# A change to a kernel

A Trainium2 kernel in Tile. Each change is traced through the code before it is run; then its result is given, and at the end why.

## The inputs

From the reference program:

~~~python
D_MODEL = 1024
BATCH = 1
SEQ = 512
DEPTH = 1
CHUNK = 64
A_HEADS = D_MODEL // 128
A_HEAD_DIM = 64
A_LEFT_CHUNKS = 8
A_BAND = A_LEFT_CHUNKS + 1
A_MAX_REL = 128
B_HEADS = D_MODEL // 128
B_Q_LORA = D_MODEL // 4
B_KV_LORA = D_MODEL // 8
B_NOPE = 64
B_ROPE = 32
B_V_DIM = 64
B_QK_DIM = B_NOPE + B_ROPE
ROPE_THETA = 10000.0
Q_BLOCK = 128
A_WIDTH = A_HEADS * A_HEAD_DIM
B_WIDTH = B_HEADS * B_V_DIM
D_MIX = A_WIDTH + B_WIDTH
IN_COLS = 3 * A_WIDTH + B_Q_LORA + B_KV_LORA + B_ROPE
D_FF = ((8 * D_MODEL // 3 + 127) // 128) * 128
EPS = 1e-6
NEG_INF = -1e30
CONV_WIDTH = D_MODEL // 2
RWKV_WIDTH = D_MODEL - CONV_WIDTH
RWKV_HEAD = 64
RWKV_HEADS = RWKV_WIDTH // RWKV_HEAD
CONV_K = 31
DECAY_LORA = 64
A_LORA = 64
GATE_LORA = 160
D_FF_2 = 2816
FFN_CONV_K = 3
N_RWKV_IN = 3 * RWKV_WIDTH + DECAY_LORA + A_LORA + GATE_LORA
N_IN = 2 * CONV_WIDTH + N_RWKV_IN
RMS_EPS = 1e-6
LN_EPS = 1e-5
LNX_EPS = 64e-5
_drawn_inputs = setup_inputs
def setup_inputs(seed=0):
    out = dict(first_inputs(seed))
    for name, value in second_inputs(seed + 1).items():
        if name != "x":
            out[name + "_2"] = value
    return out
def setup_inputs(seed=0):
    import zlib
    import numpy as np
    out = dict(_drawn_inputs(seed))
    spreads = {}
    factors = {'mix_norm': 4.59,
     'a_q_norm': 8.0,
     'a_k_norm': 8.0,
     'b_q_lat_norm': 8.0,
     'b_kv_lat_norm': 7.97,
     'b_q_nope_norm': 8.0,
     'b_q_rope_norm': 8.0,
     'b_k_nope_norm': 8.0,
     'b_k_rope_norm': 8.0,
     'ffn2_norm': 2.696,
     'mix_pre_g_2': 2.737,
     'mix_post_g_2': 3.769,
     'conv_dw_b_2': 7.093,
     'conv_ln_g_2': 15.96,
     'conv_ln_b_2': 37.096,
     'w2_2': 5.873,
     'k_k_2': 39.82,
     'k_a_2': 3.992,
     'lnx_g_2': 18.68,
     'lnx_b_2': 50.85,
     'ffn_pre_g_2': 2.869,
     'ffn_post_g_2': 4.144,
     'ffn_dw_b_2': 7.506}
    for name, (base, spread) in spreads.items():
        noise = np.random.default_rng([zlib.crc32(name.encode()), seed]).standard_normal(out[name].shape)
        drawn = base * np.exp(spread * noise) if base else spread * noise
        out[name] = __import__('jax').numpy.asarray(drawn.astype(out[name].dtype))
    for name, factor in factors.items():
        out[name] = (out[name] * factor).astype(out[name].dtype)
    return out
~~~

## The kernel

This version passes the check below. Parts that the changes do not touch are left out, as marked.

~~~python
import math
from contextlib import ExitStack, contextmanager
import numpy as np
import concourse.bacc as bacc
import concourse.bass as bass
import concourse.tile as tile
from concourse import mybir
from concourse.bass_utils import run_bass_kernel_spmd
F32 = mybir.dt.float32
F32R = mybir.dt.float32r
U32 = mybir.dt.uint32
AF = mybir.ActivationFunctionType
ALU = mybir.AluOpType
AX = mybir.AxisListType
PSUM = bass.MemoryType.PSUM
P = 128
T = 512
D = 1024
KD = D // P
FF = 2816
MF = FF // P
NH = 8
BIG = 1.0e30
def _cols(v, n=None):
    v = np.asarray(v).reshape(-1)
    k = -(-v.size // P)
    if v.size != k * P:
        v = np.concatenate([v, np.zeros(k * P - v.size, v.dtype)])
    return v.reshape(k, P).T
def _wtiles(w):
    k, m = w.shape
    return np.ascontiguousarray(w.reshape(k // P, P, m // P, P).transpose(2, 1, 0, 3))
# ... lines 33 to 93 left out
    tri = [(same & (i2[:, None] <= i2[None, :])).astype(f), (same & (i2[:, None] < i2[None, :])).astype(f)]
# ... lines 95 to 115 left out
LATE = ("mean256", "mean128", "blkB", "rot", "cos", "sin", "hide", "tri", "masks", "below")
# ... lines 117 to 157 left out
def _spans(parts):
    at, o = {}, 0
    for n, v in parts:
        at[n] = (o, o + v.shape[1])
        o += v.shape[1]
    return at
def pipe(n, *stages):
    out = []
    for t in range(n + len(stages) - 1):
        for s in reversed(range(len(stages))):
            if 0 <= t - s < n:
                cost, f = stages[s]
                out.append((cost, lambda f=f, u=t - s: f(u)))
    return out
def weave(*streams):
    total = [sum(c for c, _ in s) or 1.0 for s in streams]
    done, at = [0.0] * len(streams), [0] * len(streams)
    while True:
        left = [i for i, s in enumerate(streams) if at[i] < len(s)]
        if not left:
            return
        i = min(left, key=lambda i: (done[i] + 0.5 * streams[i][at[i]][0]) / total[i])
        cost, f = streams[i][at[i]]
        at[i] += 1
        done[i] += cost
        f()
class Net:
    def __init__(self, ctx, tc, A, out, vec_at, cst_at, dbg=None):
# ... lines 186 to 189 left out
        pool = lambda n, b=1, **k: ctx.enter_context(tc.tile_pool(name=n, bufs=b, **k))
        self.pc = pool("const")
# ... lines 192 to 194 left out
        self.ps = pool("ps", 8, space=PSUM)
# ... lines 196 to 201 left out
        for k in range(KD):
            t = self.px.tile([P, T], F32, tag=f"x{k}", name=f"x{k}")
            (nc.sync if k % 2 == 0 else nc.scalar).dma_start(t, A["x"][k * P : (k + 1) * P, :])
            self.x.append(t)
        self.vec = self.pc.tile([P, nv], F32, tag="vec", name="vec")
        nc.gpsimd.dma_start(self.vec, A["vec"])
        self.cst = self.pc.tile([P, ncst], F32, tag="cst", name="cst")
        nc.gpsimd.dma_start(self.cst, A["cst"][:, :ncst])
        self.eps = {}
        for e in (0.0, 1e-12, 1e-6, 1e-5, 64e-5):
            t = self.pc.tile([P, 1], F32, tag=f"eps{e}", name="eps")
            nc.vector.memset(t, e)
            self.eps[e] = t
    def v(self, name, j=None, n=1):
        a, b = self.vec_at[name]
        return self.vec[:, a:b] if j is None else self.vec[:, a + j : a + j + n]
    def c(self, name):
        a, b = self.cst_at[name]
        return self.cst[:, a:b]
    def bank(self, dt=F32):
        self.n += 1
        return self.ps.tile([P, T], dt, tag="ps", name=f"ps{self.n}")
    @contextmanager
    def phase(self, name, third=True):
        with self.tc.tile_pool(name=name, bufs=1) as p:
            self.pt = p
            self.slots = self.slots[:2] + ([(p, 2)] if third else [])
            yield p
    def late(self, pool, name, tag):
        a, b = self.cst_at[name]
        t = pool.tile([P, b - a], F32, tag=tag, name=name)
        self.nc.gpsimd.dma_start(t, self.A["cst"][:, a:b])
        return t
    def acc(self):
        self.n += 1
        return self.px.tile([P, T], F32, tag="acc", name=f"acc{self.n}", bufs=3)
    def tmp(self, tag, bufs=2, shape=(P, T), dt=F32):
        self.n += 1
        return self.pt.tile(list(shape), dt, tag=tag, name=f"{tag}{self.n}", bufs=bufs)
    def mm(self, *a, **k):
        self.nc.tensor.matmul(*a, **k)
    def weights(self, src, n, keep=None):
        nc = self.nc
        self.n += 1
        if keep is not None:
            pool, tags = keep
            raw, hi, lo = (
                pool.tile([P, n], dt, tag=t, name=f"{t}_w{self.n}") for t, dt in zip(tags, (F32, F32R, F32R))
# ... lines 250 to 253 left out
        raw, hi, lo = (
            pool.tile([P, D], dt, tag=f"{t}{k}", name=f"{t}_{self.n}") for t, dt in (("raw", F32), ("whi", F32R), ("wlo", F32R))
        )
        return self.split_weights(raw, hi, lo, src, n)
    def split_weights(self, raw, hi, lo, src, n):
        nc = self.nc
        nc.sync.dma_start(raw[:, :n], src)
        nc.scalar.copy(hi[:, :n], raw[:, :n])
        nc.vector.tensor_sub(lo[:, :n], raw[:, :n], hi[:, :n].bitcast(F32))
        return hi, lo
    def halves(self, hi, lo, src):
        self.nc.scalar.copy(hi, src)
        self.nc.vector.tensor_sub(lo, src, hi.bitcast(F32))
    def mm3(self, ps, w, x, start, stop):
        (wh, wl), (xh, xl) = w, x
        self.mm(ps, wh, xh, start=start, stop=False)
        self.mm(ps, wh, xl, start=False, stop=False)
        self.mm(ps, wl, xh, start=False, stop=stop)
    def dense(self, ps, src, x, m=P):
        for _, f in self.dense_steps(lambda: ps, src, x, m=m):
            f()
    def dense_steps(self, bank, src, x, after=None, m=P, split=8):
# ... lines 276 to 291 left out
    def group(self, src, n, x, afters):
        ps = [self.bank() for _ in range(n)]
        nk = len(x)
        for k in range(nk):
            wh, wl = self.weights(src[k], n * P)
            for m in range(n):
                s = slice(m * P, m * P + P)
                self.mm3(ps[m], (wh[:, s], wl[:, s]), x[k], k == 0, k == nk - 1)
        for p, after in zip(ps, afters):
            after(p)
    def add_square(self, acc, x, first, gain=1.0):
        nc = self.nc
        if first:
            nc.scalar.activation(acc, x, AF.Square, scale=gain)
        else:
            self.n += 1
            s = self.px.tile([P, T], F32, tag="sq", name=f"sq{self.n}", bufs=1)
            nc.scalar.activation(s, x, AF.Square, scale=gain)
            nc.vector.tensor_add(acc, acc, s)
    def rstd(self, acc, mat, r, eps=1e-6, rows=P):
        nc = self.nc
        ps = self.bank()
        self.mm(ps[:rows], mat[:rows, :rows], acc[:rows], start=True, stop=True)
        self.nrsqrt(r[:rows], ps[:rows], acc[:rows], eps)
    def nrsqrt(self, r, v, t, eps):
        nc = self.nc
        e = self.eps[eps][: r.shape[0]]
        nc.scalar.activation(r, v, AF.Ln, bias=e)
        nc.scalar.activation(r, r, AF.Exp, scale=-0.5)
        nc.scalar.activation(t, r, AF.Square, scale=math.sqrt(0.5))
        nc.vector.scalar_tensor_tensor(t, v, e, t, op0=ALU.add, op1=ALU.mult)
        nc.vector.scalar_tensor_tensor(r, t, -1.5, r, op0=ALU.add, op1=ALU.mult)
    def log_exp(self):
        self.tc.keep_in_program_order(self.nc.scalar.preload_act_table_set("natural_log_exp_and_others"))
    def gained(self, gain):
        nc = self.nc
        out = []
        for k in range(KD):
            hi = self.px.tile([P, T], F32R, tag=f"xh{k}", name=f"xh{k}_{self.n}")
            lo = self.px.tile([P, T], F32R, tag=f"xl{k}", name=f"xl{k}_{self.n}")
            self.n += 1
            g = gain(k)
            nc.scalar.activation(hi, self.x[k], AF.Copy, scale=g)
            nc.vector.scalar_tensor_tensor(lo, self.x[k], g, hi.bitcast(F32), op0=ALU.mult, op1=ALU.subtract)
            out.append((hi, lo))
        return out
    def stats(self):
        acc = self.acc()
        for k in range(KD):
            self.add_square(acc, self.x[k], k == 0)
        return acc
    def swiglu(self, acc, gname, gu, down, new2=None, side=()):
# ... lines 344 to 346 left out
        with self.phase("h", False) as ph:
# ... lines 348 to 351 left out
            for m in range(MF):
# ... lines 353 to 361 left out
                hi = ph.tile([P, T], F32R, tag=f"hh{m}", name=f"hh{m}_{self.n}")
                lo = ph.tile([P, T], F32R, tag=f"hl{m}", name=f"hl{m}_{self.n}")
# ... lines 364 to 378 left out
    def attention(self, acc):
        nc, A = self.nc, self.A
        new = self.acc()
        with self.phase("att", False) as pa:
            tile_ = lambda shape, tag, dt=F32, bufs=1: pa.tile(list(shape), dt, tag=tag, name=f"{tag}_{self._n()}", bufs=bufs)
# ... lines 384 to 387 left out
            def token_stats():
                ps = self.bank()
                for i in range(4):
                    self.mm(ps[:, i : i + 1], acc[:, i * P : (i + 1) * P], self.c("mean")[:, 0:1], start=True, stop=True)
                nc.vector.tensor_copy(rt[:, 4:8], ps[:, :4])
                self.nrsqrt(rt[:, 0:4], rt[:, 4:8], rt[:, 8:12], 1e-6)
                nc.vector.tensor_scalar_mul(rt[:, 0:4], rt[:, 0:4], -1.0)
                self.rstd(acc, self.c("mean"), r)
# ... lines 396 to 401 left out
            R = slice(64, 96)
            def norm_head(src, sq, gain, out, mat, rows):
                rr = self.tmp("rr")
                self.rstd(sq, mat, rr, rows=rows)
                nc.vector.scalar_tensor_tensor(out, src[:rows], gain[:rows], rr[:rows], op0=ALU.mult, op1=ALU.mult)
            def squared(src, rows=P):
                sq = self.tmp("sqa", 4)
                nc.scalar.activation(sq[:rows], src[:rows], AF.Square)
                return sq
            def rotate(x, out):
                ps = self.bank()
                self.mm(ps[:96], rot[:96, :96], x[:96], start=True, stop=True)
                t = self.tmp("hn", 1)
                nc.vector.tensor_mul(t[R], ps[R], sin[R])
                nc.vector.tensor_mul(out, x[R], cos[R])
                nc.vector.tensor_add(out, out, t[R])
            lat, sqs = {}, {}
            def lat_done(j):
                def f(ps):
                    lat[j] = tile_([P, T], f"kb{4 + j}")
                    nc.vector.tensor_mul(lat[j], ps, r)
                    if j == 1:
                        self.add_square(sqs[0], lat[1], False)
                    else:
                        sqs[j] = squared(lat[j])
                return f
            def latent(js, mat, gname, tags):
                rr = self.tmp("rr")
                self.rstd(sqs[js[0]], mat, rr)
                o = []
                for j, t in enumerate(js):
                    t = lat[t]
                    nc.vector.scalar_tensor_tensor(t, t, self.v(gname, j), rr, op0=ALU.mult, op1=ALU.mult)
                    hi, lo = (tile_([P, T], tags[2 * j + n], F32R) for n in range(2))
                    self.halves(hi, lo, t)
                    o.append((hi, lo))
                return o
# ... lines 439 to 459 left out
            def b_key(h):
                ps = self.bank()
                s = slice(h % 4 * P, (h % 4 + 1) * P)
                self.mm3(ps, [w[:, s] for w in st["wk", h // 4]], st["ck"][0], True, True)
                kb[h] = ps, squared(ps, 64)
            def b_key_norm(h):
                ps, sq = kb[h]
                kb[h] = t = tile_([P, T], f"kb{h}")
                norm_head(ps, sq, gq[:, 2:3], t[:64], blkB, 64)
                nc.scalar.copy(t[R], kr[R])
            def b_query(h):
                if h % 4 == 0:
                    st["wq"] = self.weights(A["w_uq"][h // 4], 768, (pa, ("wr", "wqh", "wql")))
                ps = self.bank()
                for k in range(2):
                    s = slice(k * 384 + h % 4 * 96, k * 384 + h % 4 * 96 + 96)
                    self.mm3(ps[:96], [w[:, s] for w in st["wq"]], st["cq"][k], k == 0, k == 1)
                qb[h] = ps, squared(ps, 96)
            def b_query_norm(h):
                ps, sq = qb[h]
                qb[h] = t = tile_([P, T], f"qb{h}")
                norm_head(ps, sq, gq[:, 1:2], t[:96], blkB, 96)
# ... lines 482 to 496 left out
            def a_done(j):
                def f(ps):
                    qka[j] = tile_([P, T], f"qa{j}")
                    nc.vector.tensor_mul(qka[j], ps, r)
                    sqs["a", j] = squared(qka[j])
                return f
            def a_norm(j):
                t = qka[j]
                norm_head(t, sqs["a", j], gq[:, 0:1] if j < 4 else self.v("ak"), t, self.c("blkm"), P)
# ... lines 506 to 509 left out
            def key_rot():
                rotate(st["kp"], kr[R])
            def key_rope():
                st["kp"] = lat[3]
                norm_head(lat[3], sqs[3], self.v("bk"), lat[3][:96], blkB, 96)
            def set_ck():
                st["ck"] = latent([2], mean128, "kvlat", ["pt4", "pt5"])
            def set_cq():
                st["cq"] = latent([0, 1], mean256, "qlat", ["pt0", "pt1", "pt2", "pt3"])
            l3, l2, l0, l1 = (lats(j) for j in (3, 2, 0, 1))
            weave(
                l3[:1] + one(1.0, token_stats) + l3[1:] + l2 + one(0.9, key_rope) + l0 + one(0.9, set_ck)
                + one(0.9, key_rot) + l1
            )
            weave(
                [(2.6, lambda k=k: a_values(k)) for k in range(8)] + a_proj,
                one(2.6, b_values) + one(0.9, set_cq)
                + pipe(NH, (0.65, b_key), (0.86, b_key_norm))
                + pipe(NH, (1.3, b_query), (0.86, b_query_norm), (0.86, lambda h: rotate(qb[h], qb[h][R]))),
            )
            a_norm(7)
            os_ = []
            for j in range(8):
                hi = self.px.tile([P, T], F32R, tag=f"xh{j}", name=f"oh{j}")
                lo = self.px.tile([P, T], F32R, tag=f"xl{j}", name=f"ol{j}")
# ... lines 535 to 537 left out
            def scores(u):
# ... lines 539 to 549 left out
                for i in range(4):
# ... lines 551 to 557 left out
                    )
                    nc.scalar.activation(e[:, :n], e[:, :n], AF.Exp, bias=mx[:, 0:1], scale=-1.0, accum_out=mx[:, 1:2])
                    nc.vector.reciprocal(mx[:, 2:3], mx[:, 1:2])
                    nc.vector.tensor_scalar_mul(e[:, :n], e[:, :n], mx[:, 2:3])
            def transposes(u):
                pts[u] = [tile_([P, T], f"pt{4 * (u % 2) + j}") for j in range(4)]
                e = dict(es)
                for j in range(4):
                    ps = self.bank()
                    for i in range(j, 4):
                        nc.tensor.transpose(ps[:, i * P : (i + 1) * P], e[i][:, j * P : (j + 1) * P], self.c("ident"))
                    nc.scalar.copy(pts[u][j][:, j * P :], ps[:, j * P :])
            def values(u):
                h = u % NH
                f, rows = h // 2, slice((h % 2) * 64, (h % 2) * 64 + 64)
                v = (vb if u < NH else va)[:, :, f * P : (f + 1) * P]
                po = self.bank()
                for j in range(4):
                    self.mm(po[:, j * P :], v[:, j, :], pts[u][j][:, j * P :], start=j == 0, stop=j == 3)
                hi, lo = os_[4 + f if u < NH else f]
                self.halves(hi[rows], lo[rows], po[rows])
            weave(pipe(2 * NH, (2.1, scores), (1.1, transposes), (2.1, values)))
            for m in range(KD):
                ps = self.bank()
                self.dense(ps, A["w_out"][m], os_[4:] + os_[:4])
                nc.vector.tensor_add(self.x[m], self.x[m], ps)
                self.add_square(new, self.x[m], m == 0)
        return new
    def modulation(self):
        nc, A = self.nc, self.A
        pm = self.px
        sc = self.pc.tile([P, KD], F32, tag="silu_c", name="silu_c")
        self.mod = self.pc.tile([P, 48], F32, tag="mod", name="mod")
        st = {}
        def start():
            nc.scalar.activation(sc, self.v("c"), AF.Silu)
        def rows(g, k):
            raw = self.pt.tile([P, D], F32, tag="ada", name=f"ada{g}_{k}", bufs=2)
            nc.gpsimd.dma_start(raw, A["ada_w"][g, k])
            if k == 0:
                st[g] = self.pt.tile([P, D], F32, tag="adas", name=f"adas{g}")
                nc.vector.tensor_scalar_mul(st[g], raw, sc[:, 0:1])
            else:
                nc.vector.scalar_tensor_tensor(st[g], raw, sc[:, k : k + 1], st[g], op0=ALU.mult, op1=ALU.add)
        def total(g):
            ps = self.bank()
            for j in range(8):
                self.mm(ps[:, j : j + 1], st[g][:, j * P : (j + 1) * P], self.c("ones")[:, 0:1], start=True, stop=True)
            o = slice(g * 8, g * 8 + 8)
            nc.vector.tensor_add(self.mod[:, o], ps[:, :8], self.v("ada_b")[:, o])
# ... lines 608 to 611 left out
    def columns(self, n):
        self.n += 1
        return self.pc.tile([P, n], F32, tag=f"col{self.n}", name=f"col{self.n}")
    def mixer(self, acc1, acc2, stop):
# ... lines 616 to 627 left out
        nc.vector.scalar_tensor_tensor(ngt, self.mod[:, 16:24], -1.0, self.v("mpost"), op0=ALU.mult, op1=ALU.mult)
        dp = self.pd
        dB = dp.tile([P, 32, 64], F32, tag="dB", name="dB")
        dT = dp.tile([4, 32, 32, 32], F32, tag="dT", name="dT")
        dX = dp.tile([4, 32, 32, 32], F32, tag="dX", name="dX")
        dY = dp.tile([KD, P, T], F32, tag="dY", name="dY")
        C = math.exp(-0.5)
        item = lambda c, f, *a: [(c, lambda: f(*a))]
        HR = lambda h: slice((h % 2) * 64, (h % 2) * 64 + 64)
        xt_ = lambda k: self.px.tile([P, T], F32, tag=f"x{k}", name=f"x{k}_{self._n()}")
        with self.tc.tile_pool(name="mix", bufs=1) as pb:
            keep = lambda shape, tag, dt=F32: pb.tile(list(shape), dt, tag=tag, name=f"{tag}_{self._n()}")
            ra = [keep([P, 2, T], f"ra{f}") for f in range(4)]
            kb = [keep([P, 2, T], f"kb{f}") for f in range(4)]
            bv = [keep([P, T], f"bv{f}") for f in range(4)]
            us = [keep([P, T + 30], f"u{j}") for j in range(4)]
            gd = [keep([P, T], f"gd{j}") for j in range(2)]
            pc = keep([P, 4, 8], "pc")
            vt = keep([P, 4, T], "vt")
            syy = keep([P, T], "syy")
            cv, solved = {}, []
            def conv(j, t):
                w, src = self.v("dww", j * 31 + t), us[j][:, t : t + T]
                if t == 0:
                    cv[j] = xt_(4 + j)
                    with self.tc.issue_after(solved[0]):
                        nc.vector.tensor_scalar(cv[j], src, w, self.v("dwb", j), op0=ALU.mult, op1=ALU.add)
                else:
                    nc.vector.scalar_tensor_tensor(cv[j], src, w, cv[j], op0=ALU.mult, op1=ALU.add)
            taps = lambda j: [(0.65, lambda t=t: conv(j, t)) for t in range(31)]
            with self.phase("mixa", False) as pa:
                tile_ = lambda shape, tag, dt=F32, bufs=1: pa.tile(list(shape), dt, tag=tag, name=f"{tag}_{self._n()}", bufs=bufs)
                tri = self.late(pa, "tri", "tri")
                below = self.late(pa, "below", "below")
                self.log_exp()
# ... lines 663 to 675 left out
                self.nrsqrt(rr, ps, t1, 1e-12)
                xs = self.modulated(fgs, rr, 0, lambda: tile_([P, T], "rf", bufs=2))
                def residual():
                    r1, t = tile_([P, T], "m"), tile_([P, T], "rn")
                    self.rstd(acc1, self.c("mean"), r1)
                    ps = self.bank()
                    self.mm(ps, self.c("mean"), acc2, start=True, stop=True)
                    nc.scalar.activation(t, r1, AF.Square)
                    nc.vector.tensor_mul(syy, t, ps)
                    for k in range(KD):
                        y = self.x[k]
                        nc.vector.scalar_tensor_tensor(y, y, nfg[:, k : k + 1], r1, op0=ALU.mult, op1=ALU.mult)
                        nc.gpsimd.dma_start(dY[k], y)
                def shifted(j, out):
                    def f(ps):
                        mu = self.v("mu", j)
                        nc.scalar.activation(out, ps, AF.Copy, scale=mu1[:, j : j + 1])
                        nc.vector.scalar_tensor_tensor(
                            out[:, 1:], ps[:, : T - 1], mu, out[:, 1:], op0=ALU.mult, op1=ALU.add
                        )
                    return f
                def dense(j, after):
                    return self.dense_steps(self.bank, A["w_in2"][j - 6], xs, after, split=4)
                st = {}
                kf, af = [None] * 4, [None] * 4
                stok = [tile_([P, T], f"s{i}") for i in range(4)]
                def rates(i):
                    if i == 0:
                        nc.scalar.activation(wt[:64], wa[:64], AF.Tanh)
                    ps = self.bank()
                    self.mm(ps, wt[:65, i * P : (i + 1) * P], w2[:65], start=True, stop=True)
                    nc.scalar.activation(stok[i], ps, AF.Sigmoid)
                def gates(f):
                    ps = self.bank()
                    self.mm(ps, a2[64:, f * P : (f + 1) * P], wa[64:], start=True, stop=True)
                    af[f] = xt_(4 + f)
                    nc.scalar.activation(af[f], ps, AF.Sigmoid, bias=self.v("a0", f))
                def keynorm(f):
                    sq = tile_([P, T], "sq", bufs=2)
                    nc.scalar.activation(sq, kf[f], AF.Square, scale=self.v("kk", f))
                    ps = self.bank()
                    self.mm(ps, self.c("blk"), sq, start=True, stop=True)
                    m = tile_([P, T], "m")
                    nc.vector.tensor_scalar_max(m, ps, 1e-24)
                    rn = tile_([P, T], "rn")
                    self.nrsqrt(rn, m, sq, 0.0)
                    kk = tile_([P, T], "kk", bufs=2)
                    nc.vector.scalar_tensor_tensor(kk, kf[f], nkk[:, f : f + 1], rn, op0=ALU.mult, op1=ALU.mult)
                    st["kk", f] = kk
                def decay(f, g):
                    fs = slice(f * P, (f + 1) * P)
                    if g == 0:
                        st["dec", f] = [tile_([P, T], n, bufs=2) for n in ("dp", "dm", "di")]
                    ex = st["dec", f]
                    ps = self.bank()
                    for i in range(2):
                        self.mm(ps[:, i * 256 : i * 256 + 256], stok[2 * g + i][:, fs], tri, start=True, stop=True)
                    v = ps.rearrange("p (i n t) -> p i n t", i=2, n=2)
                    for e, n, sgn in ((0, 0, -C), (1, 1, -C), (2, 0, C)):
                        o = ex[e][:, g * 256 : g * 256 + 256].rearrange("p (i t) -> p i t", i=2)
                        nc.scalar.activation(o, v[:, :, n, :], AF.Exp, scale=sgn)
                    if g == 1:
                        nc.scalar.copy(pc[:, f, :], ex[0].rearrange("p (c t) -> p c t", c=8)[:, :, 63])
                def products(f):
                    dp_, dm, di = st["dec", f]
                    kk, a, k = st["kk", f], af[f], kf[f]
                    nc.vector.tensor_mul(ra[f][:, 1, :], kk, dm)
                    nc.vector.scalar_tensor_tensor(kk, a, -1.0, kk, op0=ALU.mult, op1=ALU.mult)
                    nc.vector.tensor_mul(kb[f][:, 1, :], kk, di)
                    nc.vector.tensor_scalar(a, a, self.v("ka", f), ka1[:, f : f + 1], op0=ALU.mult, op1=ALU.add)
                    nc.vector.tensor_mul(k, k, a)
                    nc.vector.tensor_mul(kb[f][:, 0, :], k, di)
                def lower(f):
                    b = tile_([P, 8, 64], "B", bufs=2)
                    for hh in range(2):
                        R = slice(hh * 64, hh * 64 + 64)
                        ps = self.bank()
                        for c in range(8):
                            ct, q = slice(c * 64, c * 64 + 64), c % 2 * 64
                            o = ps[q : q + 64, c // 2 * 64 : c // 2 * 64 + 64]
                            self.mm(o, ra[f][R, 1, ct], kb[f][R, 1, ct], start=True, stop=True)
                        bc = below.unsqueeze(1).broadcast_to([P, 4, 64])
                        pv = ps[:, :256].rearrange("p (i s) -> p i s", i=4)
                        nc.vector.tensor_mul(b[:, hh * 4 : hh * 4 + 4, :], pv, bc)
                    nc.sync.dma_start(dB[:, f * 8 : f * 8 + 8, :], b)
                def reads(f):
                    rf = st["r", f]
                    s = tile_([P, T], "sq", bufs=2)
                    nc.vector.scalar_tensor_tensor(s, rf, self.v("rk", f), kf[f], op0=ALU.mult, op1=ALU.mult)
                    ps = self.bank()
                    self.mm(ps, self.c("blk"), s, start=True, stop=True)
                    nc.vector.tensor_mul(ra[f][:, 0, :], rf, st["dec", f][0])
                    nc.scalar.copy(bv[f], ps)
                def solve_start():
                    st["Bs"] = b = tile_([P, 32, 32], "Bs")
                    for g in range(4):
                        G, c = slice(g * 32, g * 32 + 32), g % 2 * 32
                        nc.sync.dma_start(b[G], dB[G, :, c : c + 32].rearrange("r u c -> u r c"))
                    st["Ts"] = t = tile_([P, 32, 32], "Ts")
                    nc.gpsimd.memset(t, 0.0)
                    nc.gpsimd.memset(t.rearrange("p r c -> p (r c)")[:, ::33], 1.0)
                def solve_step(i):
                    b, t = st["Bs"], st["Ts"]
                    n, c = 31 - i, i + 1
                    tm = tile_([P, 256], "Tm")
                    o = tm[:, : n * c].rearrange("p (r c) -> p r c", r=n)
                    nc.vector.tensor_mul(
                        o, b[:, i + 1 :, i : i + 1].broadcast_to([P, n, c]), t[:, i : i + 1, :c].broadcast_to([P, n, c])
                    )
                    ins = nc.vector.tensor_add(t[:, i + 1 :, :c], t[:, i + 1 :, :c], o)
                    if i == 30:
                        solved.append(ins.ins)
                def solve_end():
                    t = st["Ts"]
                    x = tile_([P, 32, 32], "Bs")
                    nc.scalar.copy(x, t.rearrange("p r c -> p c r"))
                    nc.sync.dma_start(dT.rearrange("b u r c -> (b u) r c"), t)
                    nc.sync.dma_start(dX.rearrange("b u r c -> (b u) r c"), x)
                def k_done(f):
                    def g(ps):
                        kf[f] = xt_(f)
                        shifted(1 + f, kf[f])(ps)
                    return g
                def r_done(f):
                    def g(ps):
                        st["r", f] = tile_([P, T], f"r{f}")
                        shifted(5 + f, st["r", f])(ps)
                    return g
                def v_done(f):
                    def g(ps):
                        st["v", f] = tile_([P, T], "rf", bufs=2)
                        shifted(9 + f, st["v", f])(ps)
                    return g
                def v_turn(f):
                    v = st["v", f]
                    ps = self.bank()
                    for i in range(4):
                        nc.tensor.transpose(ps[:, i * P : (i + 1) * P], v[:, i * P : (i + 1) * P], self.c("ident"))
                    nc.scalar.copy(vt[:, :, f * P : (f + 1) * P], ps.rearrange("p (i c) -> p i c", i=4))
                    nc.vector.tensor_mul(bv[f], bv[f], v)
                def u_done(j):
                    def g(ps):
                        nc.scalar.copy(us[j][:, 30:], ps)
                    return g
                def ug_done(j):
                    def g(ps):
                        s = tile_([P, T], "sq", bufs=2)
                        nc.scalar.activation(s, ps, AF.Sigmoid)
                        nc.vector.tensor_mul(us[j][:, 30:], us[j][:, 30:], s)
                    return g
                def gd_done(j):
                    def g(ps):
                        shifted(13 + j, gd[j])(ps)
                        nc.scalar.activation(gd[j], gd[j], AF.Sigmoid)
                    return g
                self.group(A["w_in2k"], 6, xs, [shifted(0, wa)] + [k_done(f) for f in range(4)] + [r_done(0)])
                chain = lambda f: (
                    item(0.9, keynorm, f) + item(0.9, decay, f, 0) + item(0.9, decay, f, 1) + item(0.1, products, f)
                    + item(1.8, lower, f) + item(0.9, reads, f)
                )
                uv = lambda j: dense(15 + j, u_done(j)) + dense(19 + j, ug_done(j))
                rv = lambda f: dense(9 + f, v_done(f))
                weave(
                    dense(6, r_done(1)) + dense(7, r_done(2)) + dense(8, r_done(3)) + uv(0),
                    item(0.1, residual) + sum([item(0.9, rates, i) + item(0.9, gates, i) for i in range(4)], []) + chain(0),
                )
                weave(uv(1) + uv(2), chain(1) + chain(2) + chain(3))
                weave(
                    uv(3) + sum([rv(f) + item(0.5, v_turn, f) for f in range(4)], [])
                    + dense(13, gd_done(0)) + dense(14, gd_done(1)),
                    item(0.4, solve_start) + sum([item(0.4, solve_step, i) for i in range(31)], []) + item(1, solve_end),
                )
            conv_rest = taps(0) + taps(1) + taps(2) + taps(3)
            return self.scan(ra, kb, bv, vt, gd, pc, syy, cv, conv_rest, (ncg, nlg, ngt), (dB, dT, dX, dY), stop)
    def modulated(self, g, r, at, scratch):
        nc = self.nc
        out = []
        for k in range(KD):
            hi = self.px.tile([P, T], F32R, tag=f"xh{k}", name=f"xh{k}_{self._n()}")
            lo = self.px.tile([P, T], F32R, tag=f"xl{k}", name=f"xl{k}_{self._n()}")
            t, sh = scratch(), self.mod[:, at + k : at + k + 1]
            nc.vector.scalar_tensor_tensor(t, self.x[k], g[:, k : k + 1], r, op0=ALU.mult, op1=ALU.mult)
            nc.scalar.activation(hi, t, AF.Identity, bias=sh)
            nc.vector.scalar_tensor_tensor(lo, t, sh, hi.bitcast(F32), op0=ALU.add, op1=ALU.subtract)
            out.append((hi, lo))
        return out
    def scan(self, ra, kb, bv, vt, gd, pc, syy, cv, conv_rest, gains, scratch, stop):
        nc, A = self.nc, self.A
        ncg, nlg, ngt = gains
        dB, dT, dX, dY = scratch
        item = lambda c, f, *a: [(c, lambda: f(*a))]
        HR = lambda h: slice((h % 2) * 64, (h % 2) * 64 + 64)
        CR = lambda c: slice((c % 2) * 64, (c % 2) * 64 + 64)
        HS = lambda h: slice(h * 64, h * 64 + 64)
        with self.phase("mixb", False) as pa:
            tile_ = lambda shape, tag, dt=F32, bufs=1: pa.tile(list(shape), dt, tag=tag, name=f"{tag}_{self._n()}", bufs=bufs)
            xt_ = lambda k: self.px.tile([P, T], F32, tag=f"x{k}", name=f"x{k}_{self._n()}")
# ... lines 873 to 881 left out
            for q in range(2):
                R = slice(q * 64, q * 64 + 64)
                nc.vector.tensor_copy(pcm[R, :, :, q], pc[R].rearrange("p f c -> p c f"))
            os_ = []
            for j in range(8):
                hi = self.px.tile([P, T], F32R, tag=f"xh{j}", name=f"oh{j}_{self._n()}")
                lo = self.px.tile([P, T], F32R, tag=f"xl{j}", name=f"ol{j}_{self._n()}")
                os_.append((hi, lo))
            st = {}
            def conv_mean():
                ps = self.bank()
                for j in range(4):
                    self.mm(ps, self.c("mean512"), cv[j], start=j == 0, stop=j == 3)
                for j in range(4):
                    nc.vector.tensor_sub(cv[j], cv[j], ps)
            def conv_rstd():
                ps = self.bank()
                sq = None
                for j in range(4):
                    sq = tile_([P, T], "ys", bufs=2)
                    nc.scalar.activation(sq, cv[j], AF.Square)
                    self.mm(ps, self.c("mean512"), sq, start=j == 0, stop=j == 3)
                st["cr"] = tile_([P, T], "yr", bufs=2)
                self.nrsqrt(st["cr"], ps, sq, 1e-5)
            def conv_out(j):
                t = cv[j]
                nc.vector.scalar_tensor_tensor(t, t, ncg[:, j : j + 1], st["cr"], op0=ALU.mult, op1=ALU.mult)
                nc.scalar.activation(t, t, AF.Silu, bias=self.v("clb", j))
                self.halves(*os_[j], t)
            def load(i):
                u = lambda d: d.rearrange("t (h i) s -> t h i s", i=4)[:, :, i, :]
                for q in range(2):
                    r = slice(64 * q + 32, 64 * q + 64)
                    nc.sync.dma_start(bo[r, :, :32], u(dB)[r, :, :32])
                for t, d in ((tt, dT), (xt, dX)):
                    for g in range(4):
                        c = g % 2 * 32
                        src = d[g].rearrange("(h i) r c -> r h i c", i=4)[:, :, i, :]
                        nc.sync.dma_start(t[g * 32 : g * 32 + 32, :, c : c + 32], src)
            def turn(i, n, tag):
                ps = self.bank()
                for f in range(4):
                    nc.tensor.transpose(ps[:, f * P : (f + 1) * P], kb[f][:, n, i * P : (i + 1) * P], self.c("ident"))
                st[tag, i] = t = tile_([P, T], tag, bufs=2)
                nc.scalar.copy(t, ps)
            def scores(i, n):
                ps = self.bank()
                sc = tile_([P, 2, 192], f"sc{n}", bufs=2)
                for m in range(2):
                    h = n % 2 + 4 * (n // 2) + 2 * m
                    f, R = h // 2, HR(h)
                    for c in (2 * i, 2 * i + 1):
                        ct, o = slice(c * 64, c * 64 + 64), ps[CR(c), m * 192 : m * 192 + 192]
                        self.mm(o[:, :128].rearrange("p (n t) -> p n t", n=2), kb[f][R, 0, ct], ra[f][R, :, ct], start=True, stop=True)
                        self.mm(o[:, 128:], kb[f][R, 1, ct], ra[f][R, 0, ct], start=True, stop=True)
                    st["sc", i, h] = sc[:, m]
                nc.vector.tensor_mul(sc.rearrange("p m t -> p (m t)"), ps[:, :384], masks)
            def inverse1(i):
                ps = self.bank()
                for h in range(NH):
                    for R in (slice(0, 64), slice(64, 128)):
                        self.mm(ps[R, HS(h)], bo[R, h, :], xt[R, h, :], start=True, stop=True)
                st["z", i] = z = tile_([P, T], "z")
                nc.scalar.copy(z, ps)
            def inverse2(i):
                ps = self.bank()
                for h in range(NH):
                    for R in (slice(0, 64), slice(64, 128)):
                        self.mm(ps[R, HS(h)], tt[R, h, :], st["z", i][R, HS(h)], start=True, stop=True)
                st["x64", i] = x = tile_([P, T], "x64", bufs=2)
                nc.vector.tensor_add(x, xt.rearrange("p h t -> p (h t)"), ps)
            def step1(c):
# ... lines 954 to 960 left out
                if c:
                    for f in range(4):
                        a = ra[f][:, 1, c * 64 : c * 64 + 64]
                        self.mm(ps[R, f * P : (f + 1) * P], a, st["S", c][:, f], start=False, stop=f == 3, skip_group_check=True)
                nc.scalar.copy(st["z1", i][R], ps[R])
            def step2(c):
                i, R = c // 2, CR(c)
                ps = self.bank()
                for h in range(NH):
                    self.mm(ps[R, HS(h)], st["x64", i][R, HS(h)], st["z1", i][R, HS(h)], start=True, stop=True)
                nc.scalar.copy(st["un", i][R], ps[R])
            def step3(c):
                i, R = c // 2, CR(c)
# ... lines 974 to 976 left out
                for n, x in (("kt", vt[R, i]), ("bt", st["un", i][R])):
                    for f in range(4):
                        fs = slice(f * P, (f + 1) * P)
                        self.mm(ps[:, fs], st[n, i][R, fs], x[:, fs], start=n == "kt" and f == 0, stop=n == "bt" and f == 3, skip_group_check=True)
                S = tile_([P, 4, P], "S", bufs=4)
                pv = ps.rearrange("p (f i) -> p f i", f=4)
# ... lines 983 to 990 left out
            def read(c):
# ... lines 992 to 994 left out
                for h in range(NH):
# ... lines 996 to 998 left out
                    if c:
                        self.mm(o, st["S", c][:, f, HR(h)], ra[f][:, 0, ct], start=False, stop=False)
                    self.mm(o, st["un", i][R, HS(h)], sc[R, 128:], start=False, stop=True)
                if c % 2 == 0:
                    st["y", i] = tile_([P, 4, P], "y", bufs=2)
                nc.scalar.copy(st["y", i][:, :, R], ps[:, :256].rearrange("p (f t) -> p f t", f=4))
            def norm1(i):
                y = st["y", i].rearrange("p f t -> p (f t)")
                ps = self.bank()
                self.mm(ps, self.c("blkm"), y, start=True, stop=True)
                nc.vector.tensor_sub(y, y, ps)
                st["sq", i] = sq = tile_([P, T], "ys", bufs=2)
                nc.scalar.activation(sq, y, AF.Square)
            def norm2(i):
                y4, sq = st["y", i], st["sq", i]
                rr = tile_([P, T], "yr", bufs=2)
                self.rstd(sq, self.c("blkm"), rr, 64e-5)
                y = y4.rearrange("p f t -> p (f t)")
                nc.vector.tensor_mul(y, y, rr)
            def norm3(i):
                y4, ti = st["y", i], slice(i * P, (i + 1) * P)
                pg = self.bank()
                for f in range(4):
                    fs = slice(f * P, (f + 1) * P)
                    self.mm(pg[:, fs], g2[:, fs], gd[0][:, ti], start=True, stop=False)
                    self.mm(pg[:, fs], g2b[:, fs], gd[1][:32, ti], start=False, stop=True)
                for f in range(4):
                    fs, y = slice(f * P, (f + 1) * P), y4[:, f, :]
                    nc.vector.scalar_tensor_tensor(y, y, nlg[:, f : f + 1], bv[f][:, ti], op0=ALU.mult, op1=ALU.add)
                    nc.vector.scalar_tensor_tensor(y, y, self.v("lnxb", f), pg[:, fs], op0=ALU.add, op1=ALU.mult)
                    self.halves(os_[4 + f][0][:, ti], os_[4 + f][1][:, ti], y)
            self.log_exp()
            prep = lambda i: (
                item(0.1, load, i) + item(0.5, turn, i, 0, "kt") + item(0.5, turn, i, 1, "bt")
                + sum([item(1.3, scores, i, n) for n in range(4)], []) + item(1.7, inverse1, i) + item(1.7, inverse2, i)
            )
            seq = lambda i: sum([item(1.7, step1, c) + item(0.9, step2, c) + item(1.7, step3, c) for c in (2 * i, 2 * i + 1)], [])
            post = lambda i: (
                item(2.6, read, 2 * i) + item(2.6, read, 2 * i + 1) + item(0.9, norm1, i) + item(0.9, norm2, i) + item(1.8, norm3, i)
            )
            n = len(conv_rest)
            cut = lambda a: conv_rest[n * a // 5 : n * (a + 1) // 5]
            weave(prep(0), cut(0))
            for i in range(4):
                weave(seq(i), prep(i + 1) if i < 3 else item(3.4, conv_mean) + item(3.4, conv_rstd), post(i - 1) if i else [], cut(i + 1) if i < 3 else [])
                if i == 2:
                    weave(cut(4))
            weave(post(3), sum([item(1, conv_out, j) for j in range(4)], []))
            if stop == "mix":
                for j in range(8):
# ... lines 1049 to 1054 left out
            def out_done(m):
                def g(ps):
                    t = xt_(m)
                    first = m == 0
                    self.add_square(sums[0], ps, first)
                    nc.scalar.activation(t, ps, AF.Copy, scale=ngt[:, m : m + 1])
                    self.add_square(sums[2], t, first)
                    if first:
                        nc.vector.tensor_mul(sums[1], t, ys[m])
                    else:
                        p = tile_([P, T], "ys", bufs=2)
                        nc.vector.tensor_mul(p, t, ys[m])
                        nc.vector.tensor_add(sums[1], sums[1], p)
                    ms.append(t)
# ... lines 1069 to 1073 left out
            for m in range(KD):
                weave(self.dense_steps(self.bank, A["w_out2"][m], os_, out_done(m)))
            r, r4, t = (tile_([P, T], n, bufs=2) for n in ("yr", "yr", "y"))
            self.rstd(sums[0], self.c("mean"), r)
# ... lines 1078 to 1091 left out
    def conv_ffn(self):
# ... lines 1093 to 1097 left out
        with self.phase("h2", False) as ph:
            tile_ = lambda shape, tag, dt=F32, bufs=1: ph.tile(list(shape), dt, tag=tag, name=f"{tag}_{self._n()}", bufs=bufs)
            xs = self.modulated(gs, self.r4, 24, lambda: tile_([P, T], "zg", bufs=3))
            hs, zs = {}, {}
            def taps(j):
                def g(ps):
                    m = j // 2 + MF * (j % 2)
                    w = lambda n: self.v("fdw", m * 3 + n)
                    z = tile_([P, T], "zg" if j % 2 == 0 else "zv", bufs=3 if j % 2 == 0 else 2)
                    nc.scalar.activation(z, ps, AF.Identity, bias=self.v("fdb", m), scale=w(2))
                    for n in (1, 2):
                        nc.vector.scalar_tensor_tensor(z[:, n:], ps[:, : T - n], w(2 - n), z[:, n:], op0=ALU.mult, op1=ALU.add)
                    zs[j] = z
                    if j % 2 == 0:
                        nc.scalar.activation(z, z, AF.Silu)
                        return
                    nc.vector.tensor_mul(z, z, zs[j - 1])
                    hi = tile_([P, T], f"hh{j // 2}", F32R)
                    lo = tile_([P, T], f"hl{j // 2}", F32R)
                    self.halves(hi, lo, z)
                    hs[j // 2] = (hi, lo)
                return g
# ... lines 1120 to 1124 left out
            def down_done(m):
                def g(ps):
                    self.add_square(acc, ps, m == 0)
                    t = self.px.tile([P, T], F32, tag=f"xh{m}", name=f"f{m}_{self._n()}")
                    nc.scalar.activation(t, ps, AF.Copy, scale=ngt[:, m : m + 1])
                    fs.append(t)
                return g
# ... lines 1132 to 1140 left out
    def _n(self):
        self.n += 1
        return self.n
    def dump(self):
        for k in range(KD):
            (self.nc.sync if k % 2 == 0 else self.nc.scalar).dma_start(self.out[k * P : (k + 1) * P, :], self.x[k])
    def run(self, stop=None):
        A = self.A
# ... lines 1149 to 1164 left out
def build(nc, shapes, inputs_like, stop=None):
    A = {n: nc.dram_tensor("in_" + n, s, F32, kind="ExternalInput").ap() for n, s in shapes.items()}
    out = nc.dram_tensor("out_0", (D, T), F32, kind="ExternalOutput").ap()
    with tile.TileContext(nc) as tc, ExitStack() as ctx:
        Net(ctx, tc, A, out, _spans(_vectors(inputs_like)), _spans(_constants())).run(stop)
def kernel(**inputs):
    inputs = {n: np.asarray(v) for n, v in inputs.items()}
    arrays = _arrays(inputs)
    nc = bacc.Bacc("TRN2", target_bir_lowering=False, num_devices=1)
    build(nc, {n: a.shape for n, a in arrays.items()}, inputs)
    r = run_bass_kernel_spmd(nc, [{"in_" + n: a for n, a in arrays.items()}], core_ids=[0])
    return np.ascontiguousarray(r.results[0]["out_0"].T)[None]
~~~

## The check

Each version is built for the chip and then run in the instruction-level simulator with its race detector on. The run must end, and the outputs must be finite and agree with the reference within bounds. A version can fail by a data race, a semaphore race, a deadlock, NaN or inf, wrong values, a read of memory that it has not written, or a refusal by the build. The simulator fills memory that was never written with NaN and refuses most reads of bytes that still belong to an earlier tile. Tile gives a tile its slot at its first write; tiles of one tag take their slots in the order in which the code first writes them, while other ready work may be reordered; a deadlock over slots is found when the kernel is built. The race detector takes semaphore waits and drains, with what follows from them, as order. Queue order serves between TensorE's matmuls and transposes, except in the row-tile case below; on another engine it does not order a compute instruction's write after an earlier compute instruction's read, whatever the distance. It also counts as data races, when nothing orders them, two engines on one PSUM bank and 32-partition quadrant, reads included; two matmuls from different row tiles of one tiling mode into one bank and quadrant; and two Pool instructions in which different Q7 cores both read or both write the same 16 partitions, the cores being counted from each operand's start partition. A wait on an engine's compute instruction covers its earlier compute instructions. Most reads of SBUF or PSUM bytes last written under another tensor's name are refused, padding included.

## Change 1, to the kernel above

~~~diff
--- before.py
+++ after.py
@@ -722,20 +722,18 @@
                     kk = tile_([P, T], "kk", bufs=2)
                     nc.vector.scalar_tensor_tensor(kk, kf[f], nkk[:, f : f + 1], rn, op0=ALU.mult, op1=ALU.mult)
                     st["kk", f] = kk
-                def decay(f, g):
+                def decay(f):
                     fs = slice(f * P, (f + 1) * P)
-                    if g == 0:
-                        st["dec", f] = [tile_([P, T], n, bufs=2) for n in ("dp", "dm", "di")]
-                    ex = st["dec", f]
-                    ps = self.bank()
-                    for i in range(2):
-                        self.mm(ps[:, i * 256 : i * 256 + 256], stok[2 * g + i][:, fs], tri, start=True, stop=True)
-                    v = ps.rearrange("p (i n t) -> p i n t", i=2, n=2)
-                    for e, n, sgn in ((0, 0, -C), (1, 1, -C), (2, 0, C)):
-                        o = ex[e][:, g * 256 : g * 256 + 256].rearrange("p (i t) -> p i t", i=2)
-                        nc.scalar.activation(o, v[:, :, n, :], AF.Exp, scale=sgn)
-                    if g == 1:
-                        nc.scalar.copy(pc[:, f, :], ex[0].rearrange("p (c t) -> p c t", c=8)[:, :, 63])
+                    st["dec", f] = ex = [tile_([P, T], n, bufs=2) for n in ("dp", "dm", "di")]
+                    for g in range(2):
+                        ps = self.bank()
+                        for i in range(2):
+                            self.mm(ps[:, i * 256 : i * 256 + 256], stok[2 * g + i][:, fs], tri, start=True, stop=True)
+                        v = ps.rearrange("p (i n t) -> p i n t", i=2, n=2)
+                        for e, n, sgn in ((0, 0, -C), (1, 1, -C), (2, 0, C)):
+                            o = ex[e][:, g * 256 : g * 256 + 256].rearrange("p (i t) -> p i t", i=2)
+                            nc.scalar.activation(o, v[:, :, n, :], AF.Exp, scale=sgn)
+                    nc.scalar.copy(pc[:, f, :], ex[0].rearrange("p (c t) -> p c t", c=8)[:, :, 63])
                 def products(f):
                     dp_, dm, di = st["dec", f]
                     kk, a, k = st["kk", f], af[f], kf[f]
@@ -745,6 +743,7 @@
                     nc.vector.tensor_scalar(a, a, self.v("ka", f), ka1[:, f : f + 1], op0=ALU.mult, op1=ALU.add)
                     nc.vector.tensor_mul(k, k, a)
                     nc.vector.tensor_mul(kb[f][:, 0, :], k, di)
+                    nc.vector.tensor_mul(ra[f][:, 0, :], st["r", f], dp_)
                 def lower(f):
                     b = tile_([P, 8, 64], "B", bufs=2)
                     for hh in range(2):
@@ -764,7 +763,6 @@
                     nc.vector.scalar_tensor_tensor(s, rf, self.v("rk", f), kf[f], op0=ALU.mult, op1=ALU.mult)
                     ps = self.bank()
                     self.mm(ps, self.c("blk"), s, start=True, stop=True)
-                    nc.vector.tensor_mul(ra[f][:, 0, :], rf, st["dec", f][0])
                     nc.scalar.copy(bv[f], ps)
                 def solve_start():
                     st["Bs"] = b = tile_([P, 32, 32], "Bs")
@@ -829,20 +827,18 @@
                         nc.scalar.activation(gd[j], gd[j], AF.Sigmoid)
                     return g
                 self.group(A["w_in2k"], 6, xs, [shifted(0, wa)] + [k_done(f) for f in range(4)] + [r_done(0)])
-                chain = lambda f: (
-                    item(0.9, keynorm, f) + item(0.9, decay, f, 0) + item(0.9, decay, f, 1) + item(0.1, products, f)
-                    + item(1.8, lower, f) + item(0.9, reads, f)
+                chain = pipe(
+                    4, (0.9, keynorm), (1.8, decay), (0.1, products), (1.8, lower), (0.9, reads)
                 )
                 uv = lambda j: dense(15 + j, u_done(j)) + dense(19 + j, ug_done(j))
                 rv = lambda f: dense(9 + f, v_done(f))
                 weave(
-                    dense(6, r_done(1)) + dense(7, r_done(2)) + dense(8, r_done(3)) + uv(0),
-                    item(0.1, residual) + sum([item(0.9, rates, i) + item(0.9, gates, i) for i in range(4)], []) + chain(0),
+                    dense(6, r_done(1)) + dense(7, r_done(2)) + dense(8, r_done(3))
+                    + sum([rv(f) + item(0.5, v_turn, f) for f in range(4)], []),
+                    item(0.1, residual) + sum([item(0.9, rates, i) + item(0.9, gates, i) for i in range(4)], []) + chain,
                 )
-                weave(uv(1) + uv(2), chain(1) + chain(2) + chain(3))
                 weave(
-                    uv(3) + sum([rv(f) + item(0.5, v_turn, f) for f in range(4)], [])
-                    + dense(13, gd_done(0)) + dense(14, gd_done(1)),
+                    uv(0) + uv(1) + uv(2) + uv(3) + dense(13, gd_done(0)) + dense(14, gd_done(1)),
                     item(0.4, solve_start) + sum([item(0.4, solve_step, i) for i in range(31)], []) + item(1, solve_end),
                 )
             conv_rest = taps(0) + taps(1) + taps(2) + taps(3)
~~~

### Trace

1. The hunks in order.
   - `decay(f, g)` becomes `decay(f)`. It allocates dp, dm and di (bufs=2), takes two PSUM banks in a loop over g, runs six Exp writes and one copy into `pc[:, f, :]`.
   - `products(f)` gains `nc.vector.tensor_mul(ra[f][:, 0, :], st["r", f], dp_)`, and `reads(f)` loses the same product.
   - `chain` changes from a per-f list to `pipe(4, keynorm, decay, products, lower, reads)`.
   - The first weave now pairs the r denses, then `rv(f)` and `v_turn(f)` for f = 0..3, with residual, rates, gates and the whole chain.
   - The middle weave goes, and all four `uv` join the gd denses beside the solve. Tags touched include rf, kk, sq, m, rn, dp/dm/di, B, bv, ra, vt, ps.

2. `decay`. For g=0 the matmuls use `stok[0]`, `stok[1]`; for g=1 `stok[2]`, `stok[3]`, as before. Outputs cover columns 0:256, then 256:512. The final copy reads columns 63, 127, ..., 511 of `ex[0]`, all written by both passes. Each half is 256 fp32, so one bank holds the two halves at 2 KiB. The operands and engines are unchanged. The four `rates` items precede the chain in their stream, so all of `stok` is written first.

3. The pipe order. `for s in reversed(range(len(stages)))` gives:
   - t=0: keynorm(0)
   - t=1: decay(0), keynorm(1)
   - t=2: products(0), decay(1), keynorm(2)
   - t=3: lower(0), products(1), decay(2), keynorm(3)
   - t=4: reads(0), lower(1), products(2), decay(3)
   - t=5: reads(1), lower(2), products(3)
   - t=6: reads(2), lower(3)
   - t=7: reads(3)

4. Do the two slots of dp/dm/di suffice? decay(2) is the third allocation, at t=3. The last reader of decay(0)'s tiles is products(0) at t=2, since `reads` no longer takes `st["dec", f][0]`. decay(3) at t=4 follows products(1) at t=3. With the product moved, the two slots are enough.

5. kk, also two slots: keynorm(2) at t=2 is written in code after products(0) of the same t, because the later stage comes first. keynorm(3) follows products(1) at t=3. m and rn (one slot each) are dead by the end of each keynorm. sq is used only inside one item. B is released by its DMA to `dB`. None of these needs a tile freed by later code.

6. The new operand `st["r", f]` in `products`: could the key be missing? r_done(0) runs in `self.group`, before the weave. The others come from dense(6), dense(7), dense(8). Let one dense cost c (the lines of `dense_steps` are left out). Stream A totals 7c + 4·0.5 = 7c + 2. Stream B totals 0.1 + 4·1.8 + 4·5.5 = 29.3. r_done(1), (2), (3) end at c, 2c, 3c of 7c + 2, hence below 1/7, 2/7, 3/7.
   - products(1): B has done 15.5, key 15.55/29.3 = 0.531
   - products(2): 21.05/29.3 = 0.718
   - products(3): 25.65/29.3 = 0.875
   
   Each exceeds its bound, so the r tile exists when its product is traced. Both tensor inputs are full SBUF tiles starting at partition 0, legal for VectorE.

7. `lower(f)` reads `ra[f][R, 1, ct]` and `kb[f][R, 1, ct]`, both written in products(f) one trip earlier. `reads(f)` reads `kf[f]` after `nc.vector.tensor_mul(k, k, a)`, as it did before. Those relations survive the pipe.

8. The moved `v_turn(f)`. It ends with `nc.vector.tensor_mul(bv[f], bv[f], v)`. Who writes `bv[f]` first? Only `reads(f)`, by `nc.scalar.copy(bv[f], ps)`; the tile itself is made by `keep([P, T], f"bv{f}")`, which writes nothing. Formerly every chain was woven in the first two weaves and every `v_turn` in the third, so all four writes came first. Now `v_turn` is in stream A and `reads` in stream B of one weave, and `weave` looks only at costs.

9. The key is `(done[i] + 0.5 * cost) / total[i]`, and the smaller key goes first.
   - v_turn(0): before it lie 3 r denses and rv(0), so 4c. Key = (4c + 0.25)/(7c + 2).
   - reads(0): before it lie 7.3 for the opening items, then 0.9, 2.7, 2.8 and 4.6 for t=0..3, making 18.3. Key = (18.3 + 0.45)/29.3 = 0.640.
   
   With c near 5.2 (24 matmuls at the rate of `b_key`'s three for 0.65), v_turn(0) has key 21.05/38.4 = 0.548. Does the unseen cost matter? (4c + 0.25)/(7c + 2) rises with c toward 4/7 = 0.571, never reaching 0.640. The dense calls here all have the same split, so one c serves them all, however each is divided into steps.

10. When reads(0) becomes head of B, A still runs every item with a key below 0.640, v_turn(0) among them. So v_turn(0) is emitted before reads(0) for any c. At c = 5.2, v_turn(1) has key 26.75/38.4 = 0.697 against reads(1) at 23.35/29.3 = 0.797, and v_turn(2) 32.45/38.4 = 0.845 against 26.15/29.3 = 0.892. v_turn(3), 0.9935, comes after reads(3), 0.985. Three of the four f are in the wrong order.

11. Does Tile repair the order? Dependencies follow the traced order of accesses: with v_turn(0) first, its read of bv0 has no earlier writer, and the later copy in `reads(0)` merely waits for it. The tensor_mul both reads and first writes bv0, so the read falls on bytes never written under that name: NaN fill, or bytes of a tile from a pool already closed. The printed lines contain no memset of bv. The lines left out around 663 to 675 are not seen, but even an initialisation there would leave the order wrong: the later copy would replace the product, and v would be lost from `bv[f]`.

12. Remaining places. rf has two slots: v_done(2) needs v_turn(0) done, and the code puts it earlier in the same stream, so no cycle over slots appears. `vt` is written only by `v_turn` and read in `scan`. The moved `uv` writes `us[j][:, 30:]`, read by conv in `scan`, after the last weave. `solve_start` reads `dB` after all four `lower` DMAs were traced in the first weave. These moves stand.

13. Weighing. The pipe, the slots and the r operand hold. The read of `bv[0]` in v_turn(0) precedes its writer on every weave the costs permit, which makes it certain. It should be met as a read of memory nobody has written, ahead of the NaN or wrong values that would follow from it. The forecast is failure by G.

Verdict before the run: it reads memory that it has not written, or goes out of bounds (chance of passing: 3 in 100).

### Result

The version read memory that it had not written, or went out of bounds.

~~~text
RuntimeError: Attempt to read data for sbuf tensor bv0_950_7458 (id: 1151) accessed memory that's potentially conflicting with
  - hl3_782_5227 (line 363, 
~~~

## Trying a fix

Steps 8 to 11 already found this fault. The refused read of `bv0_950_7458` is the product in `v_turn(0)`, traced before `reads(0)`; its bytes still belong to `hl3_782_5227`. The repair must hold in either order, since step 10 has f = 3 the other way.

~~~diff
--- before.py
+++ after.py
@@ -758,4 +758,10 @@
                         nc.vector.tensor_mul(b[:, hh * 4 : hh * 4 + 4, :], pv, bc)
                     nc.sync.dma_start(dB[:, f * 8 : f * 8 + 8, :], b)
+                def bonus(f, x):
+                    if ("bonus", f) in st:
+                        nc.vector.tensor_mul(bv[f], bv[f], x)
+                    else:
+                        nc.scalar.copy(bv[f], x)
+                        st["bonus", f] = True
                 def reads(f):
                     rf = st["r", f]
@@ -764,5 +770,5 @@
                     ps = self.bank()
                     self.mm(ps, self.c("blk"), s, start=True, stop=True)
-                    nc.scalar.copy(bv[f], ps)
+                    bonus(f, ps)
                 def solve_start():
                     st["Bs"] = b = tile_([P, 32, 32], "Bs")
@@ -811,5 +817,5 @@
                         nc.tensor.transpose(ps[:, i * P : (i + 1) * P], v[:, i * P : (i + 1) * P], self.c("ident"))
                     nc.scalar.copy(vt[:, :, f * P : (f + 1) * P], ps.rearrange("p (i c) -> p i c", i=4))
-                    nc.vector.tensor_mul(bv[f], bv[f], v)
+                    bonus(f, v)
                 def u_done(j):
                     def g(ps):
~~~

Whichever of `reads(f)` and `v_turn(f)` is traced first now copies its factor into `bv[f]`, and the other multiplies, so the product is the same in both orders. No tile or bank is added, and the v tile still has its last use in `v_turn`. A product reading PSUM has one PSUM input, which is legal. What remains is a second fault hidden in the moved pipe or denses; the counts of slots speak against it. Chance of passing: 90 in 100.

The patched version passed the check.

The pass confirms the cause: `bonus` now writes `bv[f]` before anything reads it, whichever item is traced first. For f = 0 that is the copy in `v_turn` and the product in `reads`; for f = 3 the reverse is likely, since its keys rest on a guessed dense cost. This cures the fault, adds no order and keeps the whole change; it was not run on a chip. No other printed place needs the same mending.

## Why change 1 failed

The rule is the check's: most reads of bytes last written under another tensor's name are refused. It decides here because `weave` orders items of different streams by cost alone, and Tile keeps the order in which conflicting accesses are traced. Before the change, every `chain` was woven before the weave that holds `v_turn`.

A chip would be harmed too (not run): Tile keeps the traced order of the two writes of `bv[0]`, so the later copy overwrites the stale product and the factor v is lost from `bv[0]`.

The trace in hindsight. Steps 8 to 10 decided it, and they hold. Recounted: stream B totals 29.3, with keys 0.640, 0.797, 0.892 and 0.985 for `reads(0)` to `reads(3)`; stream A at c = 5.2 totals 38.4, with keys 0.548, 0.697, 0.845 and 0.9935 for the `v_turn` items. All agree with the trace.

Steps 6 and 9 reckoned with the left-out `dense_steps`, and c = 5.2 in step 9 is a guess, but for f = 0 the bound holds for any c. Step 11 left open the unseen lines around 663 to 675 and the choice between NaN fill and a closed pool's bytes; the message shows that `bv[0]` had not been wholly written before the read, and that bytes it read were the closed pool's. Step 13 expected a read of memory nobody has written; that part is wrong, since the message names the bytes of an earlier tile. The slots, the r operand and the moved denses of steps 4 to 6 and 12 stand in the patched version, which passed with them unchanged.

To carry over. When work moves between interleaved streams that only balance cost, check for every tile they share that each write is still traced before the reads that need it: ahead of them in the same stream, in an earlier weave, or earlier by key at the real costs. Otherwise restore that order, or make the result the same in either order.
